# Retention and attention mixing layers with gated feed-forward blocks over 512 tokens

A Trainium2 kernel in Tile, and a series of changes to it. Each change is traced through the code, then its result is given.

The kernel keeps the 512-token state `x` in SBUF and forms most matrix products as three TensorE matmuls over high and low float32r parts (`mm3`). `Weights` streams weight slabs by DMA into four `wr` tiles and splits them into `wh` and `wl` parts, while PSUM is shared by the tags `mm` (four slots), `sm` (two) and `ax` (two). Norms are written as Python generators (`rms_chain`, `ln_chain`) that are advanced a few steps between matmul jobs, so that one half of the columns is normalised while the other half is still multiplied. The scheduler derives the waits between engines from the order in which the code accesses each tile, and `tc.high_priority` only shifts the order among ready instructions.

## The inputs

The reference program's inputs, by name, type and shape:

~~~text
x: float32 [1, 512, 1024]
ffn1_pre_g: float32 [1, 1024]
ffn1_w_gu: float32 [1, 1024, 5632]
ffn1_w_down: float32 [1, 2816, 1024]
ffn1_post_g: float32 [1, 1024]
mix_pre_g: float32 [1, 1024]
w_in: float32 [1, 1024, 1792]
conv_w: float32 [1, 4, 512]
conv_b: float32 [1, 512]
w_rg: float32 [1, 8, 64, 64]
b_rg: float32 [1, 512]
w_ig: float32 [1, 8, 64, 64]
b_ig: float32 [1, 512]
lru_lambda: float32 [1, 512]
sinks: float32 [1, 8]
g_lru_out: float32 [1, 512]
g_attn_out: float32 [1, 512]
w_o: float32 [1, 1024, 1024]
mix_post_g: float32 [1, 1024]
ffn2_pre_g: float32 [1, 1024]
ffn2_w_gu: float32 [1, 1024, 5632]
ffn2_w_down: float32 [1, 2816, 1024]
ffn2_post_g: float32 [1, 1024]
c_2: float32 [1, 1024]
ctx_2: float32 [1, 256, 1024]
c_ctx_2: float32 [1024]
ada_w_2: float32 [2, 1024, 6144]
ada_b_2: float32 [2, 6144]
ln_g_2: float32 [2, 2, 1024]
ln_b_2: float32 [2, 2, 1024]
ffn_w13_2: float32 [2, 1024, 5632]
ffn_w2_2: float32 [2, 2816, 1024]
ret_w_in_2: float32 [1024, 6144]
ret_decay_2: float32 [2, 4]
ret_w_out_2: float32 [2048, 1024]
na_w_qkv_2: float32 [1024, 3072]
na_rpb_2: float32 [16, 15, 31]
na_w_out_2: float32 [1024, 1024]
mla_w_down_2: float32 [1024, 800]
mla_q_norm_2: float32 [512]
mla_kv_norm_2: float32 [256]
mla_w_uq_2: float32 [512, 1536]
mla_w_ukv_2: float32 [256, 2048]
mla_w_out_2: float32 [1024, 1024]
hg_w_in_2: float32 [1024, 5120]
hg_lower_bounds_2: float32 [2, 1024]
hg_norm_g_2: float32 [128]
hg_w_out_2: float32 [1024, 1024]
~~~

## The kernel

This version passes the check below. Parts that the changes do not touch are left out, as marked.

~~~python
import numpy as np
from contextlib import ExitStack
import concourse.bass as bass
import concourse.tile as tile
from concourse import mybir
from concourse.masks import make_identity
F = mybir.dt.float32
R = mybir.dt.float32r
AF = mybir.ActivationFunctionType
OP = mybir.AluOpType
AX = mybir.AxisListType
PSUM = bass.MemoryType.PSUM
P = 128
KT = 8
T = 512
TC = 256
NF = 22
RMS_EPS = 1e-6
LN_EPS = 1e-5
ALPHA = 4 ** 0.25
NEG = -1e30
CH_A = ((0, 9), (9, 18), (18, 22))
CH_B = ((0, 5), (5, 10), (10, 15), (15, 19), (19, 22))
LATE = 2
ALL = slice(0, T)
HALVES = (slice(0, 256), slice(256, 512))
BAND0 = (0, 8, 24, 32)
STOP = None
URGENT = 300
def f32(ap):
    return ap.bitcast(F)
def parts(nk):
    n = -(-nk // 4)
    per = -(-nk // n)
    return [(i, min(i + per, nk)) for i in range(0, nk, per)]
class Weights:
    def __init__(self, tc, pool, specs, nraw, nparts, ahead):
        self.nc, self.pool, self.specs = tc.nc, pool, specs
        self.nraw, self.nparts, self.ahead = nraw, nparts, ahead
        self.i = self.nd = self.ns = self.live = 0
        self.raw, self.parts = {}, {}
        self.hook = self.slot = None
    def load(self, upto):
        while self.nd < min(upto, len(self.specs)):
            ap = self.specs[self.nd][1]
            n = ap.shape[1]
            t = self.pool.tile([P, 512], F, tag="wr", name=f"wr{self.nd}", bufs=self.nraw)
            self.nc.sync.dma_start(out=t[:, :n], in_=ap)
            self.raw[self.nd] = t
            self.nd += 1
    def split(self, upto):
        while self.ns < min(upto, len(self.specs)):
            tag, ap, held = self.specs[self.ns]
            if not held and self.live == self.nparts:
                break
            n = ap.shape[1]
# ... lines 57 to 60 left out
            else:
                h = self.pool.tile([P, 512], R, tag="wh", name=f"wh{self.ns}", bufs=self.nparts)
                l = self.pool.tile([P, 512], R, tag="wl", name=f"wl{self.ns}", bufs=self.nparts)
# ... lines 64 to 69 left out
    def pump(self):
        self.split(self.i + self.ahead)
        self.load(self.ns + self.nraw)
    def many(self, tag, n):
        i = self.i
        assert all(self.specs[i + j][0] == tag for j in range(n)), (self.specs[i][0], tag)
        self.split(i + n)
        self.i += n
        self.pump()
        if self.hook is not None:
            self.hook()
        return [self.parts.pop(i + j) for j in range(n)]
    def done(self, n):
        self.live -= n
def body(tc, d, out, vcol):
# ... lines 85 to 87 left out
    def spool(name, **kw):
        g = tc.tile_pool(name=name, bufs=1, reuse_waits="tile", **kw)
        p = g.__enter__()
        open_pools.append(g)
        return p
    def close():
        open_pools.pop().__exit__(None, None, None)
    specs = []
    def slabs(tag, ap, held=False):
        for i in range(ap.shape[0]):
            specs.append((tag, ap[i], held))
    def ffn_specs(name, chunks):
        for c, (f0, f1) in enumerate(chunks):
            for f in range(f0, f1):
                slabs("gu", d[name + "_gu"][f], f == 2 and chunks is CH_A)
            for m in range(8):
                ap = d[f"{name}_dn{c}"][m]
                for k0, k1 in parts(f1 - f0):
                    specs.append(("dn", ap[:, k0 * P : k1 * P], c == len(chunks) - 1))
        for f in range(NF - LATE, NF):
            slabs("gu", d[name + "_gu"][f])
# ... lines 109 to 145 left out
    W = Weights(tc, base, specs, 4, 9, 4)
    def pmm():
        return psm.tile([P, 512], F, tag="mm", name="mm", bufs=4)
    def psmall():
        return psm.tile([P, 512], F, tag="sm", name="sm", bufs=2)
    def pax():
        return psm.tile([P, 512], F, tag="ax", name="ax", bufs=2)
    def t2(w=512):
        return base.tile([P, 512], F, tag="t2", name="t2", bufs=5)[:, :w]
    def tiny(n=8, tag="tiny", bufs=8):
        return base.tile([P, 16], F, tag=tag, name=tag, bufs=bufs)[:, :n]
    vec = base.tile([P, d["vec"].shape[1]], F, name="vec")
    ident = base.tile([P, P], F, name="ident")
    ones = base.tile([P, P], F, name="ones")
    mean_w = base.tile([P, P], F, name="mean_w")
    mhalf = base.tile([P, 4], F, name="mhalf")
    mlat = base.tile([P, 2, 48], F, name="mlat")
    mctx = base.tile([P, 2, 48], F, name="mctx")
    def v(name, k=0, n=1):
        return vec[:, vcol[name] + k : vcol[name] + k + n]
    x = [base.tile([P, T], F, name=f"x{k}") for k in range(KT)]
    aH = [base.tile([P, T], R, name=f"aH{k}") for k in range(KT)]
    aL = [base.tile([P, T], R, name=f"aL{k}") for k in range(KT)]
    acc = base.tile([P, T], F, name="acc")
    acc2 = base.tile([P, T], F, name="acc2")
    accc = base.tile([P, TC], F, name="accc")
    rpre = base.tile([P, T], F, name="rpre")
    def yc(k, shape=(P, T), dt=F):
        return base.tile(list(shape), dt, tag=f"yc{k}", name=f"yc{k}")
    def mm3(ps, wh, wl, xh, xl, start, stop):
        pe.matmul(ps, wh, xh, start=start, stop=False)
        pe.matmul(ps, wh, xl, start=False, stop=False)
        pe.matmul(ps, wl, xh, start=False, stop=stop)
    def job(ps, ws, xh, xl, cs, per=4, done=0):
        nk = len(xh)
        for k in range(nk):
            wh, wl = ws[k // per]
            ks = slice((k % per) * P, (k % per + 1) * P)
            mm3(ps, wh[:, ks], wl[:, ks], xh[k][:, cs], xl[k][:, cs], k == 0, k == nk - 1)
        W.done(done)
    def skewed(n, *stages):
        for s in range(n + len(stages) - 1):
            for i in range(len(stages) - 1, -1, -1):
                if 0 <= s - i < n:
                    stages[i](s - i)
            yield
    def split(h, l, src):
        act.copy(h, src)
        dve.tensor_tensor(out=l, in0=src, in1=f32(h), op=OP.subtract)
    def mul(o, a, b):
        dve.tensor_tensor(out=o, in0=a, in1=b, op=OP.mult)
    def add(o, a, b, e=None):
        (e or dve).tensor_tensor(out=o, in0=a, in1=b, op=OP.add)
    def sub(o, a, b):
        dve.tensor_tensor(out=o, in0=a, in1=b, op=OP.subtract)
    def stt(o, a, s, b, op0, op1, e=None):
        (e or dve).scalar_tensor_tensor(out=o, in0=a, scalar=s, in1=b, op0=op0, op1=op1)
    def stat(a, w, n, eps, factor, res):
        nt = w // P
        yield
        with tc.high_priority(URGENT):
            ps = psmall()
            for j in range(nt):
                for i, p in enumerate(a):
                    pe.matmul(ps[:, j : j + 1], p[:, j * P : (j + 1) * P], ones[:, 0:1], start=i == 0, stop=i == len(a) - 1)
            s = tiny(4)
            dve.tensor_scalar(out=s[:, :nt], in0=ps[:, :nt], scalar1=1.0 / n, scalar2=eps, op0=OP.mult, op1=OP.add)
            r = tiny(4)
            pool.tensor_tensor(out=r[:, :nt], in0=s[:, :nt], in1=mhalf[:, :nt], op=OP.pow)
            dg = base.tile([P, 512], F, tag="dg", name="dg", bufs=1)
            for j in range(nt):
                dve.tensor_scalar(out=dg[:, j * P : (j + 1) * P], in0=ident[:], scalar1=r[:, j : j + 1], scalar2=factor, op0=OP.mult, op1=OP.mult)
        yield
        with tc.high_priority(URGENT):
            pb = psmall()
            pe.matmul(pb[:, :w], ones[:], dg[:, :w], start=True, stop=True)
        res.append(pb[:, :w])
    def adv(ch, n=1):
        for _ in range(n):
            next(ch, None)
    def chained(*gs):
        for g in gs:
            yield from g
    def finish(ch):
        for _ in ch:
            pass
    def both(cs):
        return acc[:, cs], acc2[:, cs]
    def sq_acc(a, src, m):
        if m < 2:
            act.activation(out=a[m], in_=src, func=AF.Square)
        else:
            s = t2(src.shape[-1])
            act.activation(out=s, in_=src, func=AF.Square)
            add(a[m % 2], a[m % 2], s, dve if m % 2 else pool)
    def pre(cs, g):
        def high(m):
            act.activation(out=aH[m][:, cs], in_=x[m][:, cs], func=AF.Copy, scale=v(g, m))
        def low(m):
            stt(aL[m][:, cs], x[m][:, cs], v(g, m), f32(aH[m][:, cs]), OP.mult, OP.subtract)
            sq_acc(both(cs), x[m][:, cs], m)
        return high, low
    def rms_chain(cs, y, gpost, factor, after, tail):
        res = []
        w = cs.stop - cs.start
        yield from stat(both(cs), w, 1024, RMS_EPS, factor, res)
        def update(m):
            t = t2(w)
            stt(t, y[m][:, cs], v(gpost, m), res[0], OP.mult, OP.mult)
            add(x[m][:, cs], x[m][:, cs], t)
        yield from skewed(KT, update, *after)
        yield from tail(cs)
    def rpre_tail(cs):
        res = []
        yield from stat(both(cs), cs.stop - cs.start, 1024, RMS_EPS, 1.0, res)
        act.copy(rpre[:, cs], res[0])
    def no_tail(cs):
        return
        yield
    def ln_chain(z, a, oh, ol, w, scale, shift, xs, xb):
        yield
        with tc.high_priority(URGENT):
            pm = psmall()
            for i in range(2):
                pe.matmul(pm[:, :w], mean_w[:], a[i], start=i == 0, stop=i == 1)
        for m in range(KT):
            sub(z[m], z[m], pm[:, :w])
            sq_acc(a, z[m], m)
            if m % 2:
                yield
        res = []
        yield from stat(a, w, 1024, LN_EPS, 1.0, res)
        tt = {}
        def scaled(m):
            mul(z[m], z[m], res[0])
            if oh is not None:
                t = tt[m] = t2(w)
                act.activation(out=t, in_=z[m], func=AF.Identity, scale=scale(m), bias=shift(m))
                act.copy(oh[m], t)
            if xs is not None:
                pool.tensor_scalar(out=z[m], in0=z[m], scalar1=xs(m), scalar2=xb(m), op0=OP.mult, op1=OP.add)
        def low(m):
            if oh is not None:
                sub(ol[m], tt.pop(m), f32(oh[m]))
        yield from skewed(KT, scaled, low)
    def view(ts, cs):
        return [t[:, cs] for t in ts]
    def first_jobs(tag, n, chain, ctx_ops=None, ctx_n=0, ctx_chain=None, ctx_last=False):
        wss, pss, cts = [], [], []
        def ctx_jobs():
            if ctx_chain is not None:
                finish(ctx_chain)
            for j in range(n - ctx_n, n):
                if len(cts) % 2 == 0:
                    pc = pax()
                ct = pc[:, (len(cts) % 2) * 256 : (len(cts) % 2 + 1) * 256]
                cts.append(ct)
                job(ct, wss[j], ctx_ops[0], ctx_ops[1], slice(0, TC))
                if chain is not None:
                    adv(chain)
        for j in range(n):
            ps = pmm() if j < 4 else pax()
            ws = W.many(tag, 2)
            wss.append(ws)
            pss.append(ps)
            job(ps[:, HALVES[0]], ws, aH, aL, HALVES[0])
            if ctx_chain is not None and not ctx_last:
                adv(ctx_chain, 2)
            if chain is not None:
                adv(chain)
        if ctx_ops is not None and not ctx_last:
            ctx_jobs()
        if chain is not None:
            finish(chain)
        cs = HALVES[1]
        for k in range(KT):
            for ws, ps in zip(wss, pss):
                wh, wl = ws[k // 4]
                ks = slice((k % 4) * P, (k % 4 + 1) * P)
                mm3(ps[:, cs], wh[:, ks], wl[:, ks], aH[k][:, cs], aL[k][:, cs], k == 0, k == KT - 1)
        if ctx_last:
            ctx_jobs()
        W.done(2 * min(n, 4))
        return pss, cts
    def ffn(chain, chunks, use_r, evac, chain_of, n_first=6, ctx=None, ctx_chain=None, ctx_chain_of=None):
        n_last = chunks[-1][1] - chunks[-1][0]
        nh = max(max(b - a for a, b in chunks) + 1, 8 + n_last)
        nhc = max(b - a for a, b in chunks) + 1
        fs = spool("ffn")
        def h_slot(_=None):
            return tuple(fs.tile([P, T], R, tag=n, name=n, bufs=nh) for n in ("hH", "hL"))
        W.slot = h_slot
        def e2(w=512):
            return fs.tile([P, 512], F, tag="e2", name="e2", bufs=3)[:, :w]
        def act_h(g, u, cs, hh, hl):
            w = g.shape[-1]
            h, s = e2(w), e2(w)
            if use_r and cs is not None:
                t, s2 = t2(w), t2(w)
                mul(t, g, rpre[:, cs])
                act.activation(out=s, in_=t, func=AF.Silu)
                pool.tensor_tensor(out=s2, in0=s, in1=rpre[:, cs], op=OP.mult)
                mul(h, s2, u)
            else:
                act.activation(out=s, in_=g, func=AF.Silu)
                mul(h, s, u)
            split(hh, hl, h)
        n_last = chunks[-1][1] - chunks[-1][0]
        pend, pendc = first_jobs("gu", n_first, chain, ctx, n_first if ctx is not None else 0, ctx_chain)
        for c, (f0, f1) in enumerate(chunks):
            hs, hc = [], []
            for f in range(f0, f1):
                cs = HALVES[0] if f >= NF - LATE else ALL
# ... lines 359 to 361 left out
                for i in range(2):
# ... lines 363 to 371 left out
                    if ctx is not None:
                        ct = pc[:, i * 256 : (i + 1) * 256]
                        job(ct, ws, ctx[0], ctx[1], slice(0, TC), done=2)
                        guc.append(ct)
                hh, hl = h_slot()
                act_h(gu[0][:, cs], gu[1][:, cs], cs, hh[:, cs], hl[:, cs])
                hs.append((hh, hl))
                if ctx is not None:
                    hh = fs.tile([P, TC], R, tag="hcH", name="hcH", bufs=nhc)
                    hl = fs.tile([P, TC], R, tag="hcL", name="hcL", bufs=nhc)
                    act_h(guc[0], guc[1], None, hh[:], hl[:])
                    hc.append((hh, hl))
            nk = f1 - f0
            ns, per = len(parts(nk)), parts(nk)[0][1]
            H, L = [a for a, _ in hs], [a for _, a in hs]
            Hc, Lc = [a for a, _ in hc], [a for _, a in hc]
            last = c == len(chunks) - 1
            wss = []
            chain1 = None
            for cs in HALVES if last else (ALL,):
                w = cs.stop - cs.start
                if chain1 is not None:
                    for f in range(NF - LATE, NF):
                        gu = []
                        for i in range(2):
                            ps = pmm()
                            job(ps[:, cs], W.many("gu", 2), aH, aL, cs, done=2)
                            gu.append(ps[:, cs])
                            adv(chain1, 3)
                        with tc.high_priority(URGENT):
                            act_h(gu[0], gu[1], cs, *(t[:, cs] for t in hs[f - f0]))
                for m in range(8):
                    if len(wss) < 8:
                        wss.append(W.many("dn", ns))
                    else:
                        W.pump()
                    ps = pmm()
                    with_c = ctx is not None and cs.start == 0
                    job(ps[:, :w], wss[m], H, L, cs, per, done=ns if not (last or with_c) else 0)
                    with tc.high_priority(URGENT if last else 0):
                        evac(m, cs, ps[:, :w], c)
                    if with_c:
                        ct = pax()[:, :TC]
                        job(ct, wss[m], Hc, Lc, slice(0, TC), per, done=0 if last else ns)
                        with tc.high_priority(URGENT if last else 0):
                            evac(m, None, ct, c)
                    if chain1 is not None:
                        adv(chain1, 2)
                if last and chain1 is None:
                    chain1 = chain_of(cs)
                    if ctx is not None:
                        chain1 = chained(chain1, ctx_chain_of())
            if last:
                finish(chain1)
                close()
                return chain_of(HALVES[1])
    def post_evac(y, nc_last):
        def evac(m, cs, ps, c):
            if c == 0:
                act.copy(y[m][:, cs], ps)
            else:
                add(y[m][:, cs], y[m][:, cs], ps)
            if c == nc_last:
                sq_acc(both(cs), y[m][:, cs], m)
        return evac
    def vec_ops():
        n = [0]
        def new(w=8):
            n[0] += 1
            return base.tile([P, w], F, name=f"c{n[0]}")
        return new
    newv = vec_ops()
    def ada_work(todo):
        ap = spool("ada")
        cl = ap.tile([P, 1024], F, name="cl")
        cc = ap.tile([P, 1024], F, name="cc")
# ... lines 448 to 452 left out
        def load(n):
            if n < len(todo):
                l, i = todo[n]
                tiles[n] = ap.tile([P, 1024], F, tag="ad", name="ad", bufs=2)
                nc.sync.dma_start(out=tiles[n][:], in_=d["ada"][l, i])
        def gen():
            load(0)
            yield
            for n, (l, i) in enumerate(todo):
                load(n + 1)
                t = tiles.pop(n)
                for c, m in ((cl, mlat), (cc, mctx)):
                    if m is mctx and l == 1 and i >= 16:
                        continue
                    junk = ap.tile([P, 1024], F, tag="junk", name="junk", bufs=1)
                    dve.scalar_tensor_tensor(out=junk[:], in0=t[:], scalar=1.0, in1=c[:], op0=OP.mult, op1=OP.mult, accum_out=m[:, l, i : i + 1])
                    yield
        return gen()
    def hook_of(g, every):
        def hook():
            for _ in range(every):
                next(g, None)
        return hook
# ... lines 476 to 492 left out
    def start_chain():
        for cs in HALVES:
            yield from rpre_tail(cs)
# ... lines 496 to 503 left out
    def dump(ts):
        for k in range(KT):
            nc.sync.dma_start(out=out[k], in_=ts[k][:])
        while open_pools:
            close()
# ... lines 509 to 512 left out
    mask = mx.tile([P, 1, 256], F, name="mask")
    nc.scalar.dma_start(out=mask[:, 0, :], in_=d["mask"])
    sink = mx.tile([P, 8], F, name="sink")
# ... lines 516 to 532 left out
    s8 = mx.tile([P, 4], F, name="s8")
    stt(s8[:], la[4], -16.0, la[5], OP.mult, OP.add)
    s16 = mx.tile([P, 4], F, name="s16")
    dve.tensor_scalar(out=s16[:], in0=s8[:], scalar1=2.0, scalar2=None, op0=OP.mult)
    xc, rg, ig = [[t[:, c] for c in range(4)] for t in (mx.tile([P, 4, T], F, tag=n, name=n) for n in "XRI")]
    for c in range(4):
        xp = mx.tile([P, 516], F, tag="xp", name="xp", bufs=2)
# ... lines 540 to 545 left out
    kH = mx.tile([P, 640], R, name="kH")
    kL = mx.tile([P, 640], R, name="kL")
    pool.memset(f32(kH[:, 0:128]), 0.0)
    pool.memset(f32(kL[:, 0:128]), 0.0)
    vH = [mx.tile([P, 4, P], R, name=f"vH{i}") for i in range(2)]
    vL = [mx.tile([P, 4, P], R, name=f"vL{i}") for i in range(2)]
# ... lines 552 to 554 left out
    def win():
        ps = pmm()
        job(ps[:], W.many("win", 2), aH, aL, ALL, done=2)
        return ps
# ... lines 559 to 583 left out
    for c in range(4):
        h = mx.tile([P, T], R, tag="ptH", name="xcH", bufs=4)
        l = mx.tile([P, T], R, tag="ptL", name="xcL", bufs=4)
# ... lines 587 to 616 left out
    S = mx.tile([P, 4, T], F, tag="R", name="S").rearrange("p a (b c) -> p (a b) c", b=2)
    yat = mx.tile([P, 4, T], F, tag="I", name="yat")
    atsq = [mx.tile([P, T], F, name=f"atsq{i}") for i in range(2)]
    for n in range(4):
# ... lines 621 to 648 left out
        for kt in kts:
            for i in range(2):
# ... lines 651 to 653 left out
                h = mx.tile([P, T], R, tag="ptH", name="ptH", bufs=4)
                l = mx.tile([P, T], R, tag="ptL", name="ptL", bufs=4)
# ... lines 656 to 669 left out
    r_at = mx.tile([P, T], F, name="r_at")
# ... lines 671 to 674 left out
    big = [mx.tile([P, 4, T], R, tag=n, name="wo" + n) for n in "RX"]
    slots = [(t[:, 2 * i], t[:, 2 * i + 1]) for t in big for i in range(2)]
    slots += [tuple(mx.tile([P, T], R, tag=n, name=n, bufs=4) for n in ("ptH", "ptL")) for _ in range(4)]
# ... lines 678 to 718 left out
    def mod(tile_, l, i):
        return lambda m: tile_[:, l, 8 * i + m : 8 * i + m + 1]
# ... lines 721 to 725 left out
    def modulate_in(cs):
        tt = {}
        def high(m):
            a = tt[m] = t2(cs.stop - cs.start)
            dve.tensor_scalar(out=a, in0=x[m][:, cs], scalar1=mod(mlat, 0, 1)(m), scalar2=mod(mlat, 0, 0)(m), op0=OP.mult, op1=OP.add)
            act.copy(aH[m][:, cs], a)
            act.activation(out=x[m][:, cs], in_=x[m][:, cs], func=AF.Copy, scale=ALPHA)
        def low(m):
            sub(aL[m][:, cs], tt.pop(m), f32(aH[m][:, cs]))
        return high, low
# ... lines 736 to 745 left out
    xcx = [l0.tile([P, TC], F, name=f"xc{k}") for k in range(KT)]
# ... lines 747 to 755 left out
    def joined(mt, l, i, lm, scale_i, shift_i):
        g, b = v("ln_g", 16 * l + 8 * i, 8), v("ln_b", 16 * l + 8 * i, 8)
        s1, sh = mt[:, lm, 8 * scale_i : 8 * scale_i + 8], mt[:, lm, 8 * shift_i : 8 * shift_i + 8]
        a, c = newv(), newv()
        mul(a[:], g, s1)
        mul(c[:], b, s1)
        add(c[:], c[:], sh)
        return (lambda m: a[:, m : m + 1]), (lambda m: c[:, m : m + 1])
    def resid(l, i):
        a, c = newv(), newv()
        dve.tensor_scalar(out=a[:], in0=v("ln_g", 16 * l + 8 * i, 8), scalar1=ALPHA, scalar2=None, op0=OP.mult)
        dve.tensor_scalar(out=c[:], in0=v("ln_b", 16 * l + 8 * i, 8), scalar1=ALPHA, scalar2=None, op0=OP.mult)
        return (lambda m: a[:, m : m + 1]), (lambda m: c[:, m : m + 1])
# ... lines 769 to 773 left out
    cH, cL = [], []
    def ctx_in():
        for k in range(KT):
            t = yc(k, (P, 2, TC), R)
            cH.append(t[:, 0])
            cL.append(t[:, 1])
        for k in range(KT):
            a = t2(TC)
            dve.tensor_scalar(out=a, in0=xcx[k][:], scalar1=mod(mctx, 0, 1)(k), scalar2=mod(mctx, 0, 0)(k), op0=OP.mult, op1=OP.add)
            split(cH[k], cL[k], a)
            pool.tensor_scalar(out=xcx[k][:], in0=xcx[k][:], scalar1=ALPHA, scalar2=None, op0=OP.mult)
        yield
    CS = slice(0, TC)
    def sum_acc(a, z, m):
        e, o = (dve if m % 2 else pool), a[m % 2]
        if m >= 2:
            add(o, z(m - 2) if m < 4 else o, z(m), e)
    def both_c():
        return accc[:], rpre[:, CS]
    def res_evac(gl, gc, n_last):
        def evac(m, cs, ps, c):
            zs = (lambda i: xcx[i][:]) if cs is None else (lambda i: x[i][:, cs])
            z = zs(m)
            g = (gc if cs is None else gl)(m)
            stt(z, ps, g, z, OP.mult, OP.add)
            if c == n_last:
                sum_acc(both_c() if cs is None else both(cs), zs, m)
        return evac
    def ln_lat(cs, j, r):
        return ln_chain(view(x, cs), both(cs), view(aH, cs), view(aL, cs), cs.stop - cs.start, *j, *r)
    def ln_ctx(j, r):
        return ln_chain([t[:] for t in xcx], both_c(), cH, cL, TC, *j, *r)
    pss, cts = first_jobs("rqk", 4, ch, (cH, cL), 4, ctx_in(), True)
    rp = spool("ret")
    lg = rp.tile([P, 8], F, name="lg")
    nlg = rp.tile([P, 8], F, name="nlg")
    cb = rp.tile([P, 8], F, name="cb")
    nc.scalar.dma_start(out=nlg[:], in_=d["decay"].broadcast_to([P, 8]))
    act.activation(out=nlg[:], in_=nlg[:], func=AF.Exp)
    dve.tensor_scalar(out=lg[:], in0=nlg[:], scalar1=-1.0, scalar2=None, op0=OP.mult)
    evac_mix = res_evac(mod(mlat, 0, 2), mod(mctx, 0, 2), 1)
    def ret_out(h, yH, yL, ycH, ycL):
        for m in range(8):
            ws = W.many("ro", 1)
            ps = pmm()
            job(ps[:], ws, yH, yL, ALL)
            evac_mix(m, ALL, ps[:], 0)
            ct = pax()[:, :TC]
            job(ct, ws, ycH, ycL, CS, done=1)
            evac_mix(m, None, ct, 0)
    prev = None
    for h in range(4):
        if h:
            pss, cts = [], []
            for m in range(4):
                ws = W.many("rqk", 2)
                ps = pmm()
                job(ps[:], ws, aH, aL, ALL)
                pss.append(ps)
                if m % 2 == 0:
                    pc = pax()
# ... lines 835 to 837 left out
        rope = rp.tile([P, 2, T], F, tag="C", name="rope")
        nc.sync.dma_start(out=rope[:], in_=d["rope"])
        qk = []
        for n in range(2):
            p1, p2 = pss[2 * n : 2 * n + 2]
            if n == 0:
                oh = [rp.tile([P, T], R, tag=f"q{i}H", name="qH") for i in range(2)]
                ol = [rp.tile([P, T], R, tag=f"q{i}L", name="qL") for i in range(2)]
                oc = [rp.tile([P, 2, TC], R, tag=f"qc{i}", name="qc") for i in range(2)]
                hl = [(oh[i][:], ol[i][:]) for i in range(2)]
                hc = [(oc[i][:, 0], oc[i][:, 1]) for i in range(2)]
            else:
                oh = [rp.tile([P, T + TC], R, tag=f"k{i}H", name="kH") for i in range(2)]
                ol = [rp.tile([P, T + TC], R, tag=f"k{i}L", name="kL") for i in range(2)]
# ... lines 852 to 878 left out
        G = rp.tile([P, 896], F, tag="G", name="G")
        g2 = rp.tile([P, 2, T], F, tag="C", name="g2").rearrange("p a b -> p (a b)")[:, :896]
# ... lines 881 to 886 left out
        C = rp.tile([P, 2, T], F, tag="C", name="C")
# ... lines 888 to 898 left out
        for s, ps in enumerate(pvs):
            hh = rp.tile([P, 512], R, tag=f"v{s}H", name="vH")
            ll = rp.tile([P, 512], R, tag=f"v{s}L", name="vL")
# ... lines 902 to 904 left out
        def scores(s, qs, w):
            ps = pax()
            for i in range(2):
                mm3(ps[:, :w], kh[i][:, s * P : (s + 1) * P], kl[i][:, s * P : (s + 1) * P], *qs[i], i == 0, i == 1)
            return ps[:, :w]
        def weigh(ps, D):
            w = ps.shape[-1]
            t = t2(w)
            stt(t, ps, 1.0 / 16, D, OP.mult, OP.mult)
            hh = rp.tile([P, T], R, tag="attH", name="attH", bufs=2)[:, :w]
            ll = rp.tile([P, T], R, tag="attL", name="attL", bufs=2)[:, :w]
            split(hh, ll, t)
            return hh, ll
        pys = [pmm() for _ in range(4)]
        ps = scores(0, ql, T)
        for s in range(6):
            D = G[:, 384 - 128 * s : 896 - 128 * s] if s < 4 else C[:, s - 4]
# ... lines 922 to 929 left out
        yr = [rp.tile([P, T], F, tag=f"q{j // 2}{'HL'[j % 2]}", name="yr") for j in range(4)]
# ... lines 931 to 938 left out
        yrc = [rp.tile([P, 2, TC], F, tag=f"qc{i}", name="yrc") for i in range(2)]
# ... lines 940 to 946 left out
        rl = rp.tile([P, 2, T], F, tag="C", name="rl")
        yH, yL, ycH, ycL = [], [], [], []
        for j in range(4):
# ... lines 950 to 961 left out
            hh = rp.tile([P, T], R, tag=f"v{j}H", name="yH")
            ll = rp.tile([P, T], R, tag=f"v{j}L", name="yL")
# ... lines 964 to 970 left out
            if j % 2 == 0:
                tt = [rp.tile([P, 2, TC], R, tag=f"v{4 + j // 2}{'HL'[i]}", name="ycx") for i in range(2)]
# ... lines 973 to 981 left out
        if h == 2:
            def slot(n):
                i = n - first_o
                if i < 2:
                    return tuple(rp.tile([P, T + TC], R, tag=f"k{i}{c}", name="wo") for c in "HL")
                if i < 4:
                    return tuple(rp.tile([P, T], R, tag=f"att{c}", name="wo", bufs=2) for c in "HL")
                if i < 6:
                    return tuple(rp.tile([P, T], R, tag=f"q{i - 4}{c}", name="wo") for c in "HL")
                if i == 6:
                    t = rp.tile([P, 2, T], R, tag="C", name="wo")
                    return t[:, 0], t[:, 1]
                return tuple(rp.tile([P, 2, TC], R, tag=f"qc{i}", name="wo").rearrange("p a b -> p (a b)") for i in range(2))
            first_o = [n for n, x_ in enumerate(specs) if x_[0] == "ro"][-8]
            W.slot = slot
    yH, yL, ycH, ycL = prev
    chain1 = None
    wss = []
    for cs in HALVES:
        for m in range(8):
            if len(wss) < 8:
                wss += W.many("ro", 1)
            else:
                W.pump()
            ps = pmm()
            job(ps[:, :256], wss[m : m + 1], yH, yL, cs)
            with tc.high_priority(URGENT):
                evac_mix(m, cs, ps[:, :256], 1)
            if chain1 is None:
                ct = pax()[:, :TC]
                job(ct, wss[m : m + 1], ycH, ycL, CS)
                with tc.high_priority(URGENT):
                    evac_mix(m, None, ct, 1)
            else:
                adv(chain1, 4)
        if chain1 is None:
            chain1 = chained(ln_lat(cs, j_l00, r_00), ln_ctx(j_c00, r_00))
        else:
            finish(chain1)
    close()
    ch = ln_lat(HALVES[1], j_l00, r_00)
    if STOP == "mixl0":
        finish(ch)
        return dump(x)
    evac_f0 = res_evac(mod(mlat, 0, 5), mod(mctx, 0, 5), len(CH_B) - 1)
    ch = ffn(ch, CH_B, False, evac_f0, lambda cs: ln_lat(cs, j_l01, r_01), 4, (cH, cL), None, lambda: ln_ctx(j_c01, (None, None)))
    if STOP == "l0":
        finish(ch)
        return dump(x)
    pss, cts = first_jobs("nqk", 4, ch, (cH, cL), 4)
    close()
    na = spool("na")
    dr = spool("dr", space=bass.MemoryType.DRAM)
    nmask = na.tile([P, 4, 32], F, name="nmask")
    nc.scalar.dma_start(out=nmask[:], in_=d["nmask"])
    evac_na = res_evac(mod(mlat, 1, 2), None, 1)
    qs, ks, kcs, vbs, vcs, os_ = {}, {}, {}, {}, {}, {}
    def q_evac(p, ps):
        t = t2()
        act.activation(out=t.rearrange("p (c r q) -> p c r q", c=4, r=8), in_=ps.rearrange("p (r c q) -> p c r q", r=8, c=4), func=AF.Copy, scale=0.125)
        hh = na.tile([P, T], R, tag="qH", name="qH", bufs=2)
        ll = na.tile([P, T], R, tag="qL", name="qL", bufs=2)
        split(hh[:], ll[:], t)
        qs[p] = hh, ll
    def k_evac(p, ps, ct):
        hh = na.tile([P, T], R, tag="kH", name="kH", bufs=2)
        ll = na.tile([P, T], R, tag="kL", name="kL", bufs=2)
        split(hh[:], ll[:], ps)
        ks[p] = hh, ll
        t = na.tile([P, 2, TC], R, tag="kc", name="kc", bufs=2)
        split(t[:, 0], t[:, 1], ct)
        kcs[p] = t
    def qk_jobs(p):
        for m in range(2):
            ws = W.many("nqk", 2)
            ps = pmm()
            job(ps[:], ws, aH, aL, ALL)
            if m == 0:
                W.done(2)
# ... lines 1061 to 1067 left out
    def v_jobs(g):
        ws = W.many("nv", 4)
        scr = dr.tile([T, 256], F, tag="scr", name="scr", bufs=2)
        vc = [na.tile([P, 2, 2, 192], R, tag="vc", name="vc", bufs=3) for _ in range(2)]
        for s in range(6):
            if s % 2 == 0:
                pb = pmm()
            ps = pb[:, (s % 2) * 256 : (s % 2 + 1) * 256]
            for k in range(KT):
                wh, wl = ws[k // 2]
                kk = slice((k % 2) * 256, (k % 2 + 1) * 256)
                if s < 4:
                    xh, xl_ = aH[k][:, s * P : (s + 1) * P], aL[k][:, s * P : (s + 1) * P]
                else:
                    xh, xl_ = cH[k][:, (s - 4) * P : (s - 3) * P], cL[k][:, (s - 4) * P : (s - 3) * P]
                mm3(ps, xh, xl_, wh[:, kk], wl[:, kk], k == 0, k == KT - 1)
            if s < 4:
                vr = na.tile([P, 256], F, tag="vr", name="vr", bufs=1)
                act.copy(vr[:], ps)
                nc.sync.dma_start(out=scr[s * P : (s + 1) * P], in_=vr[:])
            else:
                for i in range(2):
                    pool.memset(f32(vc[i][:, :, s - 4, 64:128]), 0.0)
                    src = ps[:, i * P : (i + 1) * P].rearrange("p (h f) -> p h f", h=2)
                    o = [vc[i][:, e, s - 4].rearrange("p (h f) -> p h f", h=3)[:, 0:3:2] for e in range(2)]
                    split(o[0], o[1], src)
            if s == 3:
                sv = scr.rearrange("(k r c) f -> k r c f", k=2, r=4, c=64)
                for i in range(2):
                    vb = na.tile([P, 8, P], F, tag="vb", name="vb", bufs=3)
                    for c in range(4):
                        for kt in range(2):
                            nc.sync.dma_start(out=vb[:, 2 * c + kt], in_=sv[kt, :, BAND0[c] : BAND0[c] + 32, i * P : (i + 1) * P])
                    vbs[2 * g + i] = vb
            yield
        W.done(4)
        for i in range(2):
            vcs[2 * g + i] = vc[i]
    def out_jobs(g):
        oh, ol = [os_[2 * g + i][0] for i in range(2)], [os_[2 * g + i][1] for i in range(2)]
        for m in range(8):
            if m % 2 == 0:
                w, = W.many("no", 1)
            o = (m % 2) * 256
            ps = pmm()
            job(ps[:], [(w[0][:, o : o + 256], w[1][:, o : o + 256])], oh, ol, ALL, done=m % 2)
            evac_na(m, ALL, ps[:], 0)
            yield
    def attend(p):
# ... lines 1117 to 1120 left out
        for i in range(2):
            hd = 2 * p + i
            hs = slice(64 * i, 64 * i + 64)
            U = na.tile([P, 272], F, tag="U", name="U", bufs=1)
# ... lines 1125 to 1127 left out
            for c in range(4):
                ub = na.tile([P, 8, 32], F, tag="ub", name="ub", bufs=2)
# ... lines 1130 to 1137 left out
                Pt = na.tile([P, 512], F, tag="Pt", name="Pt", bufs=5)
# ... lines 1139 to 1155 left out
            def transposed(n):
                pt = pax()
                for c in range(4):
                    pe.transpose(pt[:, c * P : (c + 1) * P], Ps[c][:, n * P : (n + 1) * P], ident[:])
                return pt
            def ctx_part(kt, first, last):
                pt = transposed(2 + kt)
                hh = na.tile([P, T], R, tag="pH", name="pH", bufs=2)
                ll = na.tile([P, T], R, tag="pL", name="pL", bufs=2)
                split(hh[:], ll[:], pt[:])
                yield
                mm3(po[:], vw[kt][0], vw[kt][1], hh[:], ll[:], first, last)
            yield from ctx_part(0, i == 0, False)
            for kt in range(2):
                pt = transposed(kt)
                pl = na.tile([P, T], F, tag="pl", name="pl", bufs=2)
                act.copy(pl[:], pt[:])
                yield
                for c in range(4):
                    cs = slice(c * P, (c + 1) * P)
                    pe.matmul(po[hs, cs], vb[:, 2 * c + kt, hs], pl[:, cs], start=False, stop=False)
            yield from ctx_part(1, False, i == 1)
        t = t2()
        act.copy(t.rearrange("p (r c q) -> p r c q", r=8, c=4), po.rearrange("p (c r q) -> p r c q", c=4, r=8))
        hh = na.tile([P, T], R, tag="oH", name="oH", bufs=2)
        ll = na.tile([P, T], R, tag="oL", name="oL", bufs=2)
        split(hh[:], ll[:], t)
        os_[p] = hh, ll
        yield
    for p in range(2):
        q_evac(p, pss[2 * p][:])
        k_evac(p, pss[2 * p + 1][:], cts[2 * p + 1])
    for p in range(8):
        gs = []
        if 1 <= p < 7:
            gs.append(qk_jobs(p + 1))
        if p % 2 and p < 7:
            gs.append(v_jobs((p + 1) // 2))
        if p % 2 == 0 and p > 0:
            gs.append(out_jobs(p // 2 - 1))
        bg = chained(*gs)
        at = attend(p)
        adv(at)
        if p == 0:
            finish(v_jobs(0))
        for _ in at:
            adv(bg)
        finish(bg)
    oh, ol = [os_[6 + i][0] for i in range(2)], [os_[6 + i][1] for i in range(2)]
    chain1 = None
    wss = []
    for cs in HALVES:
        for m in range(8):
            if m % 2 == 0 and len(wss) < 4:
                wss += W.many("no", 1)
            else:
                W.pump()
            w = wss[m // 2]
            o = (m % 2) * 256
            ps = pmm()
            job(ps[:, :256], [(w[0][:, o : o + 256], w[1][:, o : o + 256])], oh, ol, cs, done=m % 2 if cs.stop == T else 0)
            with tc.high_priority(URGENT):
                evac_na(m, cs, ps[:, :256], 1)
            if chain1 is not None and m >= 1:
                adv(chain1, 1 if m < 4 else 3)
        if chain1 is None:
            chain1 = ln_lat(cs, j_l10, r_10)
        else:
            finish(chain1)
    close()
    close()
    ch = ln_lat(HALVES[1], j_l10, r_10)
    if STOP == "mixl1":
        finish(ch)
        return dump(x)
    evac_f1 = res_evac(mod(mlat, 1, 5), None, len(CH_A) - 1)
    g11 = lambda m: v("ln_g", 24, 8)[:, m : m + 1]
    b11 = lambda m: v("ln_b", 24, 8)[:, m : m + 1]
    def last_chain(cs):
        yield from ln_chain(view(x, cs), both(cs), None, None, cs.stop - cs.start, None, None, g11, b11)
        for k in range(KT):
            nc.sync.dma_start(out=out[k][:, cs], in_=x[k][:, cs])
    ch = ffn(ch, CH_A, False, evac_f1, last_chain)
    finish(ch)
    while open_pools:
        close()
def tiles_T(a):
    return np.ascontiguousarray(a.T.reshape(-1, P, a.shape[0]))
def slab8(w):
    n = w.shape[1] // P
    return np.ascontiguousarray(w.reshape(2, 4, P, n, P).transpose(3, 0, 2, 1, 4).reshape(n, 2, P, 512))
def slab_rows(w):
    nk, n = w.shape[0] // P, w.shape[1] // P
    return np.ascontiguousarray(w.reshape(nk, P, n, P).transpose(2, 1, 0, 3).reshape(n, P, nk * P))
def gu_tiles(w):
    return np.ascontiguousarray(slab8(w).reshape(2, NF, 2, P, 512).transpose(1, 0, 2, 3, 4).reshape(NF, 4, P, 512))
def block_pairs(w):
    o = np.zeros((P, 4, P), np.float32)
    for c in range(4):
        o[:64, c, :64] = w[2 * c]
        o[64:, c, 64:] = w[2 * c + 1]
    return o.reshape(P, 512)
def kernel(**inputs):
    import concourse.bacc as bacc
    from concourse.bass_utils import run_bass_kernel_spmd
    I = {k: np.asarray(a) for k, a in inputs.items()}
    A = {"xT": tiles_T(I["x"][0]), "ctxT": tiles_T(I["ctx_2"][0])}
# ... lines 1263 to 1274 left out
    A["vec"] = np.ascontiguousarray(np.concatenate(vecs, 1))
    def put_ffn(name, gu, dn, chunks):
        A[name + "_gu"] = gu_tiles(gu)
        for c, (f0, f1) in enumerate(chunks):
            A[f"{name}_dn{c}"] = slab_rows(dn[f0 * P : f1 * P])
# ... lines 1280 to 1322 left out
    A["nmask"] = nm
    nc = bacc.Bacc("TRN2", target_bir_lowering=False, num_devices=1)
    d = {k: nc.dram_tensor(f"in_{k}", a.shape, F, kind="ExternalInput").ap() for k, a in A.items()}
    out = nc.dram_tensor("out_0", (KT, P, T), F, kind="ExternalOutput").ap()
    with tile.TileContext(nc, schedule_with_timeline_sim=True) as tc:
        if True:
            body(tc, d, out, vcol)
    r = run_bass_kernel_spmd(nc, [{f"in_{k}": a for k, a in A.items()}], core_ids=[0])
# ... lines 1331 to 1333 left out
~~~

## The check

Each version is built for the chip and then run in the instruction-level simulator with its race detector on. The run must end, and the outputs must be finite and agree with the reference within bounds. A version can fail by a data race (a PSUM bank conflict among them), a semaphore race, a deadlock, NaN or inf, wrong values, a read of memory that it has not written, or a refusal by the build. The simulator fills memory that was never written with NaN and refuses most reads of bytes that still belong to an earlier tile. Tile gives a tile its slot at its first write; tiles of one tag take their slots in the order in which the code first writes them, while other ready work may be reordered; a deadlock over slots is found when the kernel is built.

## Change 1, to the kernel above

~~~diff
--- before.py
+++ after.py
@@ -398,8 +398,7 @@
                             job(ps[:, cs], W.many("gu", 2), aH, aL, cs, done=2)
                             gu.append(ps[:, cs])
                             adv(chain1, 3)
-                        with tc.high_priority(URGENT):
-                            act_h(gu[0], gu[1], cs, *(t[:, cs] for t in hs[f - f0]))
+                        act_h(gu[0], gu[1], cs, *(t[:, cs] for t in hs[f - f0]))
                 for m in range(8):
                     if len(wss) < 8:
                         wss.append(W.many("dn", ns))
@@ -1214,8 +1213,7 @@
             o = (m % 2) * 256
             ps = pmm()
             job(ps[:, :256], [(w[0][:, o : o + 256], w[1][:, o : o + 256])], oh, ol, cs, done=m % 2 if cs.stop == T else 0)
-            with tc.high_priority(URGENT):
-                evac_na(m, cs, ps[:, :256], 1)
+            evac_na(m, cs, ps[:, :256], 1)
             if chain1 is not None and m >= 1:
                 adv(chain1, 1 if m < 4 else 3)
         if chain1 is None:
@@ -1324,7 +1322,7 @@
     nc = bacc.Bacc("TRN2", target_bir_lowering=False, num_devices=1)
     d = {k: nc.dram_tensor(f"in_{k}", a.shape, F, kind="ExternalInput").ap() for k, a in A.items()}
     out = nc.dram_tensor("out_0", (KT, P, T), F, kind="ExternalOutput").ap()
-    with tile.TileContext(nc, schedule_with_timeline_sim=True) as tc:
+    with tile.TileContext(nc) as tc:
         if True:
             body(tc, d, out, vcol)
     r = run_bass_kernel_spmd(nc, [{f"in_{k}": a for k, a in A.items()}], core_ids=[0])
~~~

The change drops the `URGENT` priority from the late `act_h` call and the last `evac_na` call, and builds the `TileContext` without `schedule_with_timeline_sim`. Two things are to be checked: whether the `mm`, `e2` and `t2` slots taken around the late `act_h` can always be released in the new order, and whether `ln_lat` still reads `x`, `acc` and `acc2` only after `evac_na` has written them.

Each late `f` takes two `mm` tiles of four slots, and `chain1`, advanced between them, takes only `sm` tiles in PSUM. `act_h` then takes two `e2` tiles of three. The multiply into `h` is the last read of `gu[1]`, and the subtract in `split` is the last read of `h`, so all four end inside the call. Under `use_r` it adds two `t2` tiles to the one `tt` tile that a chain keeps across a yield: three of five. In code order no first write meets a full tag, and a tag is served in that order. The oldest unissued instruction therefore always has its slot, whatever the priority or the timing model.

`evac_na(m, cs, ps[:, :256], 1)` writes `x[m][:, cs]`, and from `m` = 2 on `sum_acc` writes `acc` and `acc2` in the same columns. `chain1 = ln_lat(cs, j_l10, r_10)` follows all eight first-half calls, and second-half calls write columns 256 to 511 only. The `mean_w` matmuls read `acc` and `acc2` after those adds in code order, so they wait for them. Both places hold.

Verdict: it passes the check.

Result: the version passed the check.

## Change 2, on top of change 1

~~~diff
--- before.py
+++ after.py
@@ -1004,17 +1004,15 @@
                 W.pump()
             ps = pmm()
             job(ps[:, :256], wss[m : m + 1], yH, yL, cs)
-            with tc.high_priority(URGENT):
-                evac_mix(m, cs, ps[:, :256], 1)
+            evac_mix(m, cs, ps[:, :256], 1)
             if chain1 is None:
                 ct = pax()[:, :TC]
                 job(ct, wss[m : m + 1], ycH, ycL, CS)
-                with tc.high_priority(URGENT):
-                    evac_mix(m, None, ct, 1)
+                evac_mix(m, None, ct, 1)
             else:
-                adv(chain1, 4)
+                adv(chain1, 1 if m < 4 else 3)
         if chain1 is None:
-            chain1 = chained(ln_lat(cs, j_l00, r_00), ln_ctx(j_c00, r_00))
+            chain1 = ln_lat(cs, j_l00, r_00)
         else:
             finish(chain1)
     close()
@@ -1213,7 +1211,8 @@
             o = (m % 2) * 256
             ps = pmm()
             job(ps[:, :256], [(w[0][:, o : o + 256], w[1][:, o : o + 256])], oh, ol, cs, done=m % 2 if cs.stop == T else 0)
-            evac_na(m, cs, ps[:, :256], 1)
+            with tc.high_priority(URGENT):
+                evac_na(m, cs, ps[:, :256], 1)
             if chain1 is not None and m >= 1:
                 adv(chain1, 1 if m < 4 else 3)
         if chain1 is None:
@@ -1322,7 +1321,7 @@
     nc = bacc.Bacc("TRN2", target_bir_lowering=False, num_devices=1)
     d = {k: nc.dram_tensor(f"in_{k}", a.shape, F, kind="ExternalInput").ap() for k, a in A.items()}
     out = nc.dram_tensor("out_0", (KT, P, T), F, kind="ExternalOutput").ap()
-    with tile.TileContext(nc) as tc:
+    with tile.TileContext(nc, schedule_with_timeline_sim=True) as tc:
         if True:
             body(tc, d, out, vcol)
     r = run_bass_kernel_spmd(nc, [{f"in_{k}": a for k, a in A.items()}], core_ids=[0])
~~~

The change removes `URGENT` from `evac_mix`, restores it on `evac_na`, turns `schedule_with_timeline_sim` on, alters the `adv` counts, and sets `chain1` to `ln_lat` without `chained`. Two things are to be checked: whether `cH`, `cL` and `xcx` hold the result of `ln_ctx(j_c00, r_00)` when `ffn` reads them, and whether the `sm` and `t2` slots can be released under the new `adv` counts.

`ln_ctx` hands `cH, cL` to `ln_chain` as `oh, ol`. The deleted `ln_ctx(j_c00, r_00)` was the call that rewrote them between the retention mixer and `ffn`. Now `evac_mix(m, None, ct, 1)` leaves the raw residual sum in `xcx[m]`, and `cH`, `cL` still hold what `ctx_in` put there with `split(cH[k], cL[k], a)`. `ffn` still receives `None` as `ctx_chain`, so `ctx_jobs` skips `finish(ctx_chain)` and its `job(ct, wss[j], ctx_ops[0], ctx_ops[1], slice(0, TC))` multiplies the mixer's old input. `evac_f0` then adds to an `xcx` that was not normalised or rescaled after the mixer.

The counts `1 if m < 4 else 3` give 16 steps, and `ln_chain` has 16 yields. Its `pm`, `ps` and `pb` follow one another in `sm`, and one `tt` tile stays open in `t2`, so the slots are released.

Every byte read was written, so nothing stops the run. `ln_ctx(j_c01, (None, None))` later normalises the wrong `xcx`, `nqk` and `v_jobs` take context keys and values from it, and attention carries finite wrong numbers into `x` and `out`.

Verdict: it gives wrong values.

Result: the version gave wrong values.

~~~text
output 0 (1, 512, 1024): relative error 2.280e-01 (under 2e-2 is asked for); farthest at (0, 174, 570): -4.276442527770996 for 4.530412673950195
~~~

## Change 3, on top of change 1

~~~diff
--- before.py
+++ after.py
@@ -223,9 +223,6 @@
     def adv(ch, n=1):
         for _ in range(n):
             next(ch, None)
-    def chained(*gs):
-        for g in gs:
-            yield from g
     def finish(ch):
         for _ in ch:
             pass
@@ -264,10 +261,9 @@
         yield
     def ln_chain(z, a, oh, ol, w, scale, shift, xs, xb):
         yield
-        with tc.high_priority(URGENT):
-            pm = psmall()
-            for i in range(2):
-                pe.matmul(pm[:, :w], mean_w[:], a[i], start=i == 0, stop=i == 1)
+        pm = psmall()
+        for i in range(2):
+            pe.matmul(pm[:, :w], mean_w[:], a[i], start=i == 0, stop=i == 1)
         for m in range(KT):
             sub(z[m], z[m], pm[:, :w])
             sq_acc(a, z[m], m)
@@ -327,7 +323,7 @@
             ctx_jobs()
         W.done(2 * min(n, 4))
         return pss, cts
-    def ffn(chain, chunks, use_r, evac, chain_of, n_first=6, ctx=None, ctx_chain=None, ctx_chain_of=None):
+    def ffn(chain, chunks, use_r, evac, chain_of, n_first=6, ctx=None, ctx_chain=None):
         n_last = chunks[-1][1] - chunks[-1][0]
         nh = max(max(b - a for a, b in chunks) + 1, 8 + n_last)
         nhc = max(b - a for a, b in chunks) + 1
@@ -397,7 +393,7 @@
                             ps = pmm()
                             job(ps[:, cs], W.many("gu", 2), aH, aL, cs, done=2)
                             gu.append(ps[:, cs])
-                            adv(chain1, 3)
+                            adv(chain1, 2)
                         act_h(gu[0], gu[1], cs, *(t[:, cs] for t in hs[f - f0]))
                 for m in range(8):
                     if len(wss) < 8:
@@ -407,19 +403,15 @@
                     ps = pmm()
                     with_c = ctx is not None and cs.start == 0
                     job(ps[:, :w], wss[m], H, L, cs, per, done=ns if not (last or with_c) else 0)
-                    with tc.high_priority(URGENT if last else 0):
-                        evac(m, cs, ps[:, :w], c)
+                    evac(m, cs, ps[:, :w], c)
                     if with_c:
                         ct = pax()[:, :TC]
                         job(ct, wss[m], Hc, Lc, slice(0, TC), per, done=0 if last else ns)
-                        with tc.high_priority(URGENT if last else 0):
-                            evac(m, None, ct, c)
+                        evac(m, None, ct, c)
                     if chain1 is not None:
-                        adv(chain1, 2)
+                        adv(chain1)
                 if last and chain1 is None:
                     chain1 = chain_of(cs)
-                    if ctx is not None:
-                        chain1 = chained(chain1, ctx_chain_of())
             if last:
                 finish(chain1)
                 close()
@@ -1004,30 +996,32 @@
                 W.pump()
             ps = pmm()
             job(ps[:, :256], wss[m : m + 1], yH, yL, cs)
-            with tc.high_priority(URGENT):
-                evac_mix(m, cs, ps[:, :256], 1)
+            evac_mix(m, cs, ps[:, :256], 1)
             if chain1 is None:
                 ct = pax()[:, :TC]
                 job(ct, wss[m : m + 1], ycH, ycL, CS)
-                with tc.high_priority(URGENT):
-                    evac_mix(m, None, ct, 1)
+                evac_mix(m, None, ct, 1)
             else:
-                adv(chain1, 4)
+                adv(chain1, 1 if m < 4 else 3)
         if chain1 is None:
-            chain1 = chained(ln_lat(cs, j_l00, r_00), ln_ctx(j_c00, r_00))
+            chain1 = ln_lat(cs, j_l00, r_00)
         else:
             finish(chain1)
     close()
     ch = ln_lat(HALVES[1], j_l00, r_00)
+    chc = ln_ctx(j_c00, r_00)
     if STOP == "mixl0":
         finish(ch)
+        finish(chc)
         return dump(x)
     evac_f0 = res_evac(mod(mlat, 0, 5), mod(mctx, 0, 5), len(CH_B) - 1)
-    ch = ffn(ch, CH_B, False, evac_f0, lambda cs: ln_lat(cs, j_l01, r_01), 4, (cH, cL), None, lambda: ln_ctx(j_c01, (None, None)))
+    ch = ffn(ch, CH_B, False, evac_f0, lambda cs: ln_lat(cs, j_l01, r_01), 4, (cH, cL), chc)
+    chc = ln_ctx(j_c01, (None, None))
     if STOP == "l0":
         finish(ch)
+        finish(chc)
         return dump(x)
-    pss, cts = first_jobs("nqk", 4, ch, (cH, cL), 4)
+    pss, cts = first_jobs("nqk", 4, ch, (cH, cL), 4, chc)
     close()
     na = spool("na")
     dr = spool("dr", space=bass.MemoryType.DRAM)
@@ -1184,6 +1178,9 @@
     for p in range(2):
         q_evac(p, pss[2 * p][:])
         k_evac(p, pss[2 * p + 1][:], cts[2 * p + 1])
+    def chain_all(gs):
+        for g in gs:
+            yield from g
     for p in range(8):
         gs = []
         if 1 <= p < 7:
@@ -1192,7 +1189,7 @@
             gs.append(v_jobs((p + 1) // 2))
         if p % 2 == 0 and p > 0:
             gs.append(out_jobs(p // 2 - 1))
-        bg = chained(*gs)
+        bg = chain_all(gs)
         at = attend(p)
         adv(at)
         if p == 0:
~~~

The change removes most `URGENT` blocks, lowers `adv` counts, and moves each `ln_ctx` from `chained` into the following `first_jobs` as `ctx_chain`. Two things are to be checked: whether the interleaved `ln_lat` and `ln_ctx` can share the `sm`, `dg` and `t2` slots without a circular wait, and whether each `ln_ctx` finishes writing `cH` and `cL` before `ctx_jobs` reads them.

`sm` has two slots and `dg` one. Each of the four passes of `first_jobs` advances `ctx_chain` twice and `chain` once. The context `pm` is written at `j` = 0 and last read by `sub` for `m` = 7 at `j` = 2; the latent `pm` is written at `j` = 1. At `j` = 3 the context `ps` is written and read into `s`, then `pb` is written; each time the latent `pm` is the only other open tile. The latent `ps` and `dg` come at the third context job, after `finish(ctx_chain)`. Each chain keeps one `tt` tile across a yield, within the five `t2` slots. Every wait points to an earlier line, so no circle forms.

`xcx`, `accc` and `rpre[:, CS]` get their sums from `evac_mix` or `evac_f0` before `chc` is advanced. For `gu` and `nqk`, `ctx_jobs` begins with `finish(ctx_chain)`, so all eight `act.copy(oh[m], t)` and `sub(ol[m], tt.pop(m), f32(oh[m]))` precede the `job(ct, ...)` that reads `ctx_ops`. The lower `adv` counts drop no step, because `finish(chain1)` runs what remains.

Verdict: it passes the check.

Result: the version passed the check.

## Change 4, on top of change 3

~~~diff
--- before.py
+++ after.py
@@ -26,7 +26,6 @@
 HALVES = (slice(0, 256), slice(256, 512))
 BAND0 = (0, 8, 24, 32)
 STOP = None
-URGENT = 300
 def f32(ap):
     return ap.bitcast(F)
 def parts(nk):
@@ -203,22 +202,20 @@
     def stat(a, w, n, eps, factor, res):
         nt = w // P
         yield
-        with tc.high_priority(URGENT):
-            ps = psmall()
-            for j in range(nt):
-                for i, p in enumerate(a):
-                    pe.matmul(ps[:, j : j + 1], p[:, j * P : (j + 1) * P], ones[:, 0:1], start=i == 0, stop=i == len(a) - 1)
-            s = tiny(4)
-            dve.tensor_scalar(out=s[:, :nt], in0=ps[:, :nt], scalar1=1.0 / n, scalar2=eps, op0=OP.mult, op1=OP.add)
-            r = tiny(4)
-            pool.tensor_tensor(out=r[:, :nt], in0=s[:, :nt], in1=mhalf[:, :nt], op=OP.pow)
-            dg = base.tile([P, 512], F, tag="dg", name="dg", bufs=1)
-            for j in range(nt):
-                dve.tensor_scalar(out=dg[:, j * P : (j + 1) * P], in0=ident[:], scalar1=r[:, j : j + 1], scalar2=factor, op0=OP.mult, op1=OP.mult)
+        ps = psmall()
+        for j in range(nt):
+            for i, p in enumerate(a):
+                pe.matmul(ps[:, j : j + 1], p[:, j * P : (j + 1) * P], ones[:, 0:1], start=i == 0, stop=i == len(a) - 1)
+        s = tiny(4)
+        dve.tensor_scalar(out=s[:, :nt], in0=ps[:, :nt], scalar1=1.0 / n, scalar2=eps, op0=OP.mult, op1=OP.add)
+        r = tiny(4)
+        pool.tensor_tensor(out=r[:, :nt], in0=s[:, :nt], in1=mhalf[:, :nt], op=OP.pow)
+        dg = base.tile([P, 512], F, tag="dg", name="dg", bufs=1)
+        for j in range(nt):
+            dve.tensor_scalar(out=dg[:, j * P : (j + 1) * P], in0=ident[:], scalar1=r[:, j : j + 1], scalar2=factor, op0=OP.mult, op1=OP.mult)
         yield
-        with tc.high_priority(URGENT):
-            pb = psmall()
-            pe.matmul(pb[:, :w], ones[:], dg[:, :w], start=True, stop=True)
+        pb = psmall()
+        pe.matmul(pb[:, :w], ones[:], dg[:, :w], start=True, stop=True)
         res.append(pb[:, :w])
     def adv(ch, n=1):
         for _ in range(n):
~~~

The change deletes the constant `URGENT` and emits both halves of `stat` at ordinary priority. Two things are to be checked: whether the `sm` tiles and the single `dg` slot can be handed on without a circular wait when two chains that use `stat` interleave, and whether no remaining line of the kernel refers to `URGENT`.

In `first_jobs` the context chain moves two steps per pass and the latent chain one. The first writes in tag `sm` stand in this code order: context `pm` at `j` = 0, latent `pm` at `j` = 1, context `ps` and `pb` at `j` = 3, latent `ps` at the third context job and latent `pb` at the fourth. Their own slot included, the open tiles number 1, 2, 2, 2, 1 and 1, because the context `pm` ends at `j` = 2, `ps` ends with the write of `s`, and `finish(ctx_chain)` ends `pb`. The context `dg` is read by its `pb` matmul at `j` = 3, three context jobs before the latent `dg` is written. Two `sm` slots and one `dg` slot suffice in code order, and the tags are served in that order, so priority 300 was not what prevented a circle.

In the version it starts from, the printed lines with `URGENT` are three: the constant and the two `with` lines of `stat`. The diff deletes all three, and the `pm` block, `evac`, `evac_mix`, `evac_na` and `act_h` already stand without it, so no printed line looks up the missing name.

Verdict: it passes the check.

Result: the version passed the check.

## Change 5, on top of change 3

~~~diff
--- before.py
+++ after.py
@@ -26,7 +26,6 @@
 HALVES = (slice(0, 256), slice(256, 512))
 BAND0 = (0, 8, 24, 32)
 STOP = None
-URGENT = 300
 def f32(ap):
     return ap.bitcast(F)
 def parts(nk):
@@ -203,22 +202,20 @@
     def stat(a, w, n, eps, factor, res):
         nt = w // P
         yield
-        with tc.high_priority(URGENT):
-            ps = psmall()
-            for j in range(nt):
-                for i, p in enumerate(a):
-                    pe.matmul(ps[:, j : j + 1], p[:, j * P : (j + 1) * P], ones[:, 0:1], start=i == 0, stop=i == len(a) - 1)
-            s = tiny(4)
-            dve.tensor_scalar(out=s[:, :nt], in0=ps[:, :nt], scalar1=1.0 / n, scalar2=eps, op0=OP.mult, op1=OP.add)
-            r = tiny(4)
-            pool.tensor_tensor(out=r[:, :nt], in0=s[:, :nt], in1=mhalf[:, :nt], op=OP.pow)
-            dg = base.tile([P, 512], F, tag="dg", name="dg", bufs=1)
-            for j in range(nt):
-                dve.tensor_scalar(out=dg[:, j * P : (j + 1) * P], in0=ident[:], scalar1=r[:, j : j + 1], scalar2=factor, op0=OP.mult, op1=OP.mult)
+        ps = psmall()
+        for j in range(nt):
+            for i, p in enumerate(a):
+                pe.matmul(ps[:, j : j + 1], p[:, j * P : (j + 1) * P], ones[:, 0:1], start=i == 0, stop=i == len(a) - 1)
+        s = tiny(4)
+        dve.tensor_scalar(out=s[:, :nt], in0=ps[:, :nt], scalar1=1.0 / n, scalar2=eps, op0=OP.mult, op1=OP.add)
+        r = tiny(4)
+        pool.tensor_tensor(out=r[:, :nt], in0=s[:, :nt], in1=mhalf[:, :nt], op=OP.pow)
+        dg = base.tile([P, 512], F, tag="dg", name="dg", bufs=1)
+        for j in range(nt):
+            dve.tensor_scalar(out=dg[:, j * P : (j + 1) * P], in0=ident[:], scalar1=r[:, j : j + 1], scalar2=factor, op0=OP.mult, op1=OP.mult)
         yield
-        with tc.high_priority(URGENT):
-            pb = psmall()
-            pe.matmul(pb[:, :w], ones[:], dg[:, :w], start=True, stop=True)
+        pb = psmall()
+        pe.matmul(pb[:, :w], ones[:], dg[:, :w], start=True, stop=True)
         res.append(pb[:, :w])
     def adv(ch, n=1):
         for _ in range(n):
@@ -323,7 +320,7 @@
             ctx_jobs()
         W.done(2 * min(n, 4))
         return pss, cts
-    def ffn(chain, chunks, use_r, evac, chain_of, n_first=6, ctx=None, ctx_chain=None):
+    def ffn(chain, chunks, use_r, evac, chain_of, n_first=6, ctx=None, ctx_chain=None, ctx_chain_of=None):
         n_last = chunks[-1][1] - chunks[-1][0]
         nh = max(max(b - a for a, b in chunks) + 1, 8 + n_last)
         nhc = max(b - a for a, b in chunks) + 1
@@ -393,7 +390,7 @@
                             ps = pmm()
                             job(ps[:, cs], W.many("gu", 2), aH, aL, cs, done=2)
                             gu.append(ps[:, cs])
-                            adv(chain1, 2)
+                            adv(chain1, 3)
                         act_h(gu[0], gu[1], cs, *(t[:, cs] for t in hs[f - f0]))
                 for m in range(8):
                     if len(wss) < 8:
~~~

The change deletes `URGENT` and its blocks in `stat`, adds an unused `ctx_chain_of` parameter to `ffn`, and advances `chain1` by three steps per late job. Two things are to be checked: whether the `sm`, `dg` and `t2` slots can be released with `stat` at ordinary priority, and whether the faster `chain1` touches only columns of `aH`, `aL` and `rpre` that the late jobs do not need.

In the second half of `ffn` only `chain1` uses `stat`. Its `pm` ends with the eighth `sub`, `ps` ends with the write of `s`, and `pb` ends with the last `scaled`, so one of two `sm` slots is open at a time; `dg` is read by the `pb` matmul before any later `dg`. In `first_jobs` a context chain runs beside the latent one and the two open at most two `sm` tiles, while the context `dg` is read before the latent one is written. `chain1` keeps at most one `tt` tile across a yield and `act_h` takes two `t2` tiles at most, three of five. Code order alone frees every slot.

The late jobs pass `cs` = `HALVES[1]`, so they read columns 256 to 511 of `aH` and `aL`, and `act_h` reads those columns of `rpre`. `chain1` was made by `chain_of(cs)` with `HALVES[0]`; `view(aH, cs)`, `modulate_in` and `rpre_tail` all slice by that `cs`, columns 0 to 255. More steps per job only move these writes earlier. The new parameter stands after `ctx_chain`, so `chc` still binds eighth.

Verdict: it passes the check.

Result: the version passed the check.

## Change 6, on top of change 3

~~~diff
--- before.py
+++ after.py
@@ -26,7 +26,6 @@
 HALVES = (slice(0, 256), slice(256, 512))
 BAND0 = (0, 8, 24, 32)
 STOP = None
-URGENT = 300
 def f32(ap):
     return ap.bitcast(F)
 def parts(nk):
@@ -203,22 +202,20 @@
     def stat(a, w, n, eps, factor, res):
         nt = w // P
         yield
-        with tc.high_priority(URGENT):
-            ps = psmall()
-            for j in range(nt):
-                for i, p in enumerate(a):
-                    pe.matmul(ps[:, j : j + 1], p[:, j * P : (j + 1) * P], ones[:, 0:1], start=i == 0, stop=i == len(a) - 1)
-            s = tiny(4)
-            dve.tensor_scalar(out=s[:, :nt], in0=ps[:, :nt], scalar1=1.0 / n, scalar2=eps, op0=OP.mult, op1=OP.add)
-            r = tiny(4)
-            pool.tensor_tensor(out=r[:, :nt], in0=s[:, :nt], in1=mhalf[:, :nt], op=OP.pow)
-            dg = base.tile([P, 512], F, tag="dg", name="dg", bufs=1)
-            for j in range(nt):
-                dve.tensor_scalar(out=dg[:, j * P : (j + 1) * P], in0=ident[:], scalar1=r[:, j : j + 1], scalar2=factor, op0=OP.mult, op1=OP.mult)
+        ps = psmall()
+        for j in range(nt):
+            for i, p in enumerate(a):
+                pe.matmul(ps[:, j : j + 1], p[:, j * P : (j + 1) * P], ones[:, 0:1], start=i == 0, stop=i == len(a) - 1)
+        s = tiny(4)
+        dve.tensor_scalar(out=s[:, :nt], in0=ps[:, :nt], scalar1=1.0 / n, scalar2=eps, op0=OP.mult, op1=OP.add)
+        r = tiny(4)
+        pool.tensor_tensor(out=r[:, :nt], in0=s[:, :nt], in1=mhalf[:, :nt], op=OP.pow)
+        dg = base.tile([P, 512], F, tag="dg", name="dg", bufs=1)
+        for j in range(nt):
+            dve.tensor_scalar(out=dg[:, j * P : (j + 1) * P], in0=ident[:], scalar1=r[:, j : j + 1], scalar2=factor, op0=OP.mult, op1=OP.mult)
         yield
-        with tc.high_priority(URGENT):
-            pb = psmall()
-            pe.matmul(pb[:, :w], ones[:], dg[:, :w], start=True, stop=True)
+        pb = psmall()
+        pe.matmul(pb[:, :w], ones[:], dg[:, :w], start=True, stop=True)
         res.append(pb[:, :w])
     def adv(ch, n=1):
         for _ in range(n):
@@ -393,7 +390,7 @@
                             ps = pmm()
                             job(ps[:, cs], W.many("gu", 2), aH, aL, cs, done=2)
                             gu.append(ps[:, cs])
-                            adv(chain1, 2)
+                            adv(chain1, 3)
                         act_h(gu[0], gu[1], cs, *(t[:, cs] for t in hs[f - f0]))
                 for m in range(8):
                     if len(wss) < 8:
~~~

The change deletes `URGENT` and its blocks in `stat`, and advances `chain1` by three steps instead of two after each late `gu` job in `ffn`. Two things are to be checked: whether the `sm` and `dg` slots can be handed on without a circular wait at ordinary priority, and whether the `t2` tiles of `chain1` and the late `act_h` can be released in their new order.

`ln_chain` takes its `sm` tiles one after another: `pm` until the `sub` for `m` = 7, `ps` until `s` is written, `pb` until the last `mul` by `res[0]`. In `first_jobs` the context chain's `ps` and `pb` come at `j` = 3, when only the latent `pm` is open beside them, two of two. The latent `dg` is written after the third context job, long after the context `pb` matmul has read its own `dg`. These lines stand in that order in the code and each tag is served in code order, so without the priority each slot still waits only on an earlier line.

Four late jobs now advance `chain1` by 12 steps. For `ln_lat` the first `act_h` comes after 6 of them, before any `scaled`; the second comes after 12, with `tt[4]` open, because `low(m - 1)` precedes `scaled(m)` in each step. Under `use_r` a call adds two `t2` tiles, which makes at most three of five, and both end inside `act_h`. The eight later `adv(chain1)` calls and `finish(chain1)` close the last `tt`. Both places hold.

Verdict: it passes the check.

Result: the version passed the check.
